# A change to a kernel

A Trainium2 kernel in Tile. Each change is traced through the code before it is run; then its result is given, and at the end why.

## The inputs

From the reference program:

~~~python
D_MODEL = 2048
BATCH = 1
SEQ = 256
DEPTH = 1
D_MIX = D_MODEL
HEAD_DIM = 64
NSA_HEADS = 16
NSA_KV_GROUPS = 2
NSA_REP = NSA_HEADS // NSA_KV_GROUPS
NSA_WIDTH = NSA_HEADS * HEAD_DIM
KV_WIDTH = NSA_KV_GROUPS * HEAD_DIM
CMP_BLOCK = 32
CMP_STRIDE = 16
CMP_HIDDEN = 256
SEL_BLOCK = 64
SEL_TOPK = 16
WINDOW = 512
Q_BLOCK = 128
FORCED_SCORE = 1.0e4
SSM_WIDTH = D_MIX - NSA_WIDTH
SSM_HEADDIM = 64
SSM_HEADS = SSM_WIDTH // SSM_HEADDIM
SSM_GROUPS = 4
SSM_REP = SSM_HEADS // SSM_GROUPS
SSM_STATE = 128
CONV_WIDTH = 4
CHUNK = 256
XBC_WIDTH = SSM_WIDTH + 2 * SSM_GROUPS * SSM_STATE
ROPE_THETA = 500000.0
ROT_DIM = HEAD_DIM // 4
N_EXPERT_GROUPS = 4
EXPERTS_PER_GROUP = 8
N_EXPERTS = N_EXPERT_GROUPS * EXPERTS_PER_GROUP
EXPERT_TOPK = 2
D_EXPERT = 512
MOE_BLOCK = 128
DEEPNORM_ALPHA = (2 * DEPTH) ** 0.25
DEEPNORM_BETA = (8 * DEPTH) ** -0.25
NORM_EPS = 1e-5
PROJ_WIDTHS = (NSA_WIDTH, 6 * KV_WIDTH, 3 * NSA_HEADS, SSM_WIDTH, XBC_WIDTH, SSM_HEADS)
~~~

The reference program's inputs, by name, type and shape:

~~~text
x: float32 [1, 256, 2048]
positions: int32 [1, 256]
w_in: float32 [1, 2048, 4928]
cmp_k_pe: float32 [1, 32, 64]
cmp_k_w1: float32 [1, 2048, 256]
cmp_k_b1: float32 [1, 256]
cmp_k_w2: float32 [1, 256, 64]
cmp_v_pe: float32 [1, 32, 64]
cmp_v_w1: float32 [1, 2048, 256]
cmp_v_b1: float32 [1, 256]
cmp_v_w2: float32 [1, 256, 64]
conv_w: float32 [1, 4, 1, 2048]
conv_b: float32 [1, 2048]
dt_bias: float32 [1, 16]
a_log: float32 [1, 16]
d_skip: float32 [1, 16]
ssm_norm_w: float32 [1, 1024]
w_out: float32 [1, 2048, 2048]
ln1_g: float32 [1, 2048]
ln1_b: float32 [1, 2048]
w_router_group: float32 [1, 2048, 4]
b_router_group: float32 [1, 4]
w_router_expert: float32 [1, 2048, 32]
b_router_expert: float32 [1, 32]
w_gate: float32 [1, 32, 2048, 512]
w_up: float32 [1, 32, 2048, 512]
w_down: float32 [1, 32, 512, 2048]
ln2_g: float32 [1, 2048]
ln2_b: float32 [1, 2048]
~~~

## The kernel

This version passes the check below. Parts that the changes do not touch are left out, as marked.

~~~python
import math
from contextlib import ExitStack
import numpy as np
import concourse.bass as bass
import concourse.tile as tile
from concourse import mybir
from concourse._compat import with_exitstack
F32 = mybir.dt.float32
F32R = mybir.dt.float32r
BF16 = mybir.dt.bfloat16
I32 = mybir.dt.int32
AF = mybir.ActivationFunctionType
OP = mybir.AluOpType
X = mybir.AxisListType.X
PSUM = bass.MemoryType.PSUM
P = 128
T = 256
D = 2048
KT = D // P
NEG = -1.0e30
ALPHA = 2.0 ** 0.25
EPS = 1e-5
TINY = float(np.finfo(np.float32).tiny)
INV_FREQ = (np.float32(500000.0) ** (-np.arange(0, 16, 2, dtype=np.float32) / np.float32(16))).astype(np.float32)
# ... lines 25 to 27 left out
MAGIC = 12582912.0
NE = 32
CAP = 64
FE = 512
NBLK = 7
RAW = (0, 1, 2, 3)
SPLIT = ((4, 5), (6, 7), (8, 9))
XT_HI, XT_LO = (10, 11), (12, 13)
QS = (14, 15)
KS = 16
YN_HI, YN_LO = 17, 18
XBC = (19, 20)
XTOK = (19, 20)
EARLY, CMP = 16, 19
CW1 = ((14, 15), (17, 18))
KHL, QHL = 20, (17, 20)
DXS, U2, ZS = 14, 15, 16
YS_HI, YS_LO = 10, 11
ACC = (12, 13)
HP = (17, 18)
RT = 19
XGS = 19
RING = (20, 14, 16, 15, 21, 22, 0, 1, 2, 3, 8, 9, 4, 5, 6, 7, 10, 11)
OVER = (4, 5, 6, 7)
def bcast_rows(ap, n=P):
    return bass.AP(tensor=ap.tensor, offset=ap.offset, ap=[[0, n]] + [list(d) for d in ap.ap])
@with_exitstack
def block_kernel(ctx: ExitStack, tc: tile.TileContext, I: dict, out: bass.AP):
    nc = tc.nc
    pe, dve, act, pool = nc.tensor, nc.vector, nc.scalar, nc.gpsimd
    consts = ctx.enter_context(tc.tile_pool(name="consts", bufs=1))
    big = ctx.enter_context(tc.tile_pool(name="big", bufs=1))
    ps = ctx.enter_context(tc.tile_pool(name="ps", bufs=1, space=PSUM))
    ctx.enter_context(tc.manual_schedule())
    BANKS = {"acc": 3, "s": 2, "t": 2, "o": 1}
    def bank(tag, name, dt=F32):
        return ps.tile([P, 512], dt, name=name, tag=tag, bufs=BANKS[tag])
    extra = {}
    def slot(i, name, dt=F32):
        if i > 20:
            return extra[0].tile([P, 2048], dt, name=name, tag=f"s{i}")
        return big.tile([P, 2048], dt, name=name, tag=f"s{i}")
    def f(ap):
        return ap.bitcast(F32)
    w_in, w_out = I["w_in"][0], I["w_out"][0]
    x_tok = [slot(XTOK[a], f"xtok{a}") for a in range(2)]
    def load_x(c):
        for a in range(2):
            nc.sync.dma_start(x_tok[a][:, c * 512:(c + 1) * 512], I["x"][0][a * P:(a + 1) * P, c * 512:(c + 1) * 512])
    early = slot(EARLY, "early")
    w_gd = early[:, :KT * 64].rearrange("p (k c) -> p k c", c=64)
    ident = consts.tile([P, P], F32, name="ident")
# ... lines 80 to 83 left out
    fr = fctx.enter_context(tc.tile_pool(name="front", bufs=1))
    wk = fctx.enter_context(tc.tile_pool(name="fwork", bufs=2))
# ... lines 86 to 89 left out
    pos_i = fr.tile([P, 2], I32, name="pos_i")
    nc.scalar.dma_start(pos_i, I["positions"][0].rearrange("(a p) -> p a", p=P))
    posc_i = fr.tile([16, 1], I32, name="posc_i")
# ... lines 93 to 95 left out
    dtb = fr.tile([P, 16], F32, name="dtb")
    nega = fr.tile([P, 16], F32, name="nega")
    dsk = fr.tile([P, 16], F32, name="dsk")
    cw2v = fr.tile([P, 2, 64], F32, name="cw2v")
    off, at = {}, 0
    for n, r in rows:
        off[n] = at
        at += r
    def load_gd(c):
        r = slice(512 * c, 512 * (c + 1))
        nc.sync.dma_start(w_gd[:, 4 * c:4 * c + 4, 0:48], w_in[r, 1792:1840].rearrange("(k p) c -> p k c", p=P))
        nc.sync.dma_start(w_gd[:, 4 * c:4 * c + 4, 48:64], w_in[r, 4912:4928].rearrange("(k p) c -> p k c", p=P))
    def load_small():
        for n, r in rows:
            a = I[n]
            nc.sync.dma_start(prm[off[n]:off[n] + r, :], bass.AP(tensor=a.tensor, offset=a.offset, ap=[[P, r], [1, P]]))
        for j, n in enumerate(("ln1_g", "ln1_b")):
            nc.gpsimd.dma_start(prm2[16 * j:16 * j + 16, :], I[n][0].rearrange("(k p) -> k p", p=P))
        nc.gpsimd.dma_start(dtb, bcast_rows(I["dt_bias"][0]))
        nc.gpsimd.dma_start(nega, bcast_rows(I["a_log"][0]))
        nc.gpsimd.dma_start(dsk, bcast_rows(I["d_skip"][0]))
        nc.gpsimd.dma_start(cw2v, I["cmp_v_w2"][0].rearrange("(k p) c -> p k c", p=P))
        nc.gpsimd.dma_start(ln1[:, 0], I["ln1_g"][0].rearrange("(p k) -> p k", p=P))
        nc.gpsimd.dma_start(ln1[:, 1], I["ln1_b"][0].rearrange("(p k) -> p k", p=P))
    identb = fr.tile([P, P], BF16, name="identb")
    identr = fr.tile([P, P], F32R, name="identr")
    maskb = fr.tile([P, P], BF16, name="maskb")
    dve.memset(maskb, 0.0)
    pool.affine_select(maskb, maskb, pattern=[[-1, P]], compare_op=OP.is_ge, fill=NEG, base=0,
                       channel_multiplier=1)
    sel = fr.tile([P, 2, 64], F32, name="sel")
    dve.memset(sel, 1.0)
    for j in range(2):
        pool.affine_select(sel[:, j], sel[:, j], pattern=[[-2, 64]], compare_op=OP.is_equal, fill=0.0, base=-j,
                           channel_multiplier=1)
    tri = fr.tile([P, T], F32, name="tri")
    dve.memset(tri, 1.0)
    pool.affine_select(tri, tri, pattern=[[1, T]], compare_op=OP.is_ge, fill=0.0, base=0,
                       channel_multiplier=-1)
    cm01 = fr.tile([P, 2, 16], F32, name="cm01")
    dve.memset(cm01, 1.0)
    pool.affine_select(cm01, cm01, pattern=[[P, 2], [-16, 16]], compare_op=OP.is_ge, fill=0.0, base=-31,
                       channel_multiplier=1)
    blockm = fr.tile([P, 8], F32, name="blockm")
    dve.memset(blockm, 1.0)
    pool.affine_select(blockm, blockm, pattern=[[-16, 8]], compare_op=OP.is_ge, fill=0.0, base=0,
                       channel_multiplier=1)
    pool.affine_select(blockm, blockm, pattern=[[16, 8]], compare_op=OP.is_ge, fill=0.0, base=15,
                       channel_multiplier=-1)
    oh2 = early[:64, 1408:1440].rearrange("p (j c) -> p j c", j=2)
    dve.memset(oh2, 1.0)
    for j in range(2):
        pool.affine_select(oh2[:, j], oh2[:, j], pattern=[[-1, 16]], compare_op=OP.is_equal, fill=0.0, base=-32 * j,
                           channel_multiplier=1)
    psel2 = early[:, 1280:1408].rearrange("p (j v c) -> p j v c", j=2, v=2)
    dve.memset(psel2, 1.0)
    for j in range(2):
        pool.affine_select(psel2[:, j], psel2[:, j], pattern=[[-64, 2], [-1, 32]], compare_op=OP.is_equal, fill=0.0,
                           base=-32 * j, channel_multiplier=1)
    psel = fr.tile([P, 2, 32], F32, name="psel")
    dve.tensor_add(psel, psel2[:, 0], psel2[:, 1])
    ones = consts.tile([P, P], F32, name="ones")
    dve.memset(ones, 1.0)
    onesb = consts.tile([P, P], BF16, name="onesb")
    dve.memset(onesb, 1.0)
    strictb = consts.tile([P, P], BF16, name="strictb")
    dve.memset(strictb, 1.0)
    pool.affine_select(strictb, strictb, pattern=[[1, P]], compare_op=OP.is_gt, fill=0.0, base=0,
                       channel_multiplier=-1)
    epsc = consts.tile([P, 1], F32, name="epsc")
    dve.memset(epsc, EPS)
    slots = consts.tile([P, P], F32, name="slots")
    pool.iota(slots, pattern=[[1, P]], base=1, channel_multiplier=0, allow_small_or_imprecise_dtypes=True)
    desc = consts.tile([P, NE], F32, name="desc")
    pool.iota(desc, pattern=[[-1, NE]], base=NE, channel_multiplier=0, allow_small_or_imprecise_dtypes=True)
    bi = consts.tile([P, 8], F32, name="bi")
    pool.iota(bi, pattern=[[1, 8]], base=0, channel_multiplier=0, allow_small_or_imprecise_dtypes=True)
    ln1 = consts.tile([P, 2, KT], F32, name="ln1")
    dve.tensor_copy(identb, ident)
    dve.tensor_copy(identr, ident)
    cmneg = fr.tile([P, 2, 16], F32, name="cmneg")
    dve.tensor_scalar(cmneg, cm01, -1.0, -NEG, op0=OP.add, op1=OP.mult)
    ohr = fr.tile([64, 16], F32R, name="ohr")
    dve.tensor_add(ohr, oh2[:, 0], oh2[:, 1])
# ... lines 180 to 183 left out
    NP = len(pieces)
    raws, splits = {}, {}
    def load(i):
        if i >= NP:
            return
        n, c0, w, k4 = pieces[i]
        src = w_out if n[0] == "o" else w_in
        cols = 256 if n == "a" else 512
        t = slot(RAW[i % 4], f"raw{i}").rearrange("p (k c) -> p k c", k=4)[:, :, :cols]
        nc.sync.dma_start(t, src[k4 * 512:(k4 + 1) * 512, c0:c0 + cols].rearrange("(k p) c -> p k c", p=P))
        raws[i] = t
    def split(i):
        if i >= NP:
            return
        n, c0, w, k4 = pieces[i]
        hi = slot(SPLIT[i % 3][0], "w_hi", F32R).rearrange("p (k c) -> p k c", k=4)
        lo = slot(SPLIT[i % 3][1], "w_lo", F32R).rearrange("p (k c) -> p k c", k=4)
        parts = [(slice(0, 512), raws[i])]
        if n == "a":
            parts = [(slice(0, 256), raws[i]), (slice(256, 320), w_gd[:, 4 * k4:4 * k4 + 4])]
        for s, raw in parts:
            act.copy(hi[:, :, s], raw)
            dve.tensor_tensor(lo[:, :3, s], raw[:, :3], f(hi[:, :3, s]), op=OP.subtract)
            pool.tensor_tensor(lo[:, 3:, s], raw[:, 3:], f(hi[:, 3:, s]), op=OP.subtract)
        splits[i] = hi, lo
        load(i + 4)
    for i in range(4):
        load_x(i)
        load_gd(i)
        load(i)
    xh = [slot(XT_HI[h], f"xh{h}", F32R).rearrange("p (k t) -> p k t", t=T) for h in range(2)]
    xl = [slot(XT_LO[h], f"xl{h}", F32R).rearrange("p (k t) -> p k t", t=T) for h in range(2)]
    def x_t(c):
        for a in range(2):
            pt = bank("t", "p_xt")
            for k in range(4):
                pe.transpose(pt[:, k * P:(k + 1) * P], x_tok[a][:, (4 * c + k) * P:(4 * c + k + 1) * P], ident)
            ptv = pt.rearrange("p (k t) -> p k t", k=4)
            k0 = 4 * (c % 2)
            hi = xh[c // 2][:, k0:k0 + 4, a * P:(a + 1) * P]
            act.copy(hi, ptv)
            dve.tensor_tensor(xl[c // 2][:, k0:k0 + 4, a * P:(a + 1) * P], ptv, f(hi), op=OP.subtract)
    cw1 = []
    def load_cw1():
        for kv, sl in enumerate(CW1):
            src = I["cmp_k_w1" if kv == 0 else "cmp_v_w1"][0].rearrange("(k p) c -> p k c", p=P)
            tl = [slot(s, "cw1").rearrange("p (k c) -> p k c", c=256) for s in sl]
            for h in range(2):
                nc.sync.dma_start(tl[h], src[:, 8 * h:8 * h + 8])
            cw1.append(tl)
    pcol = fr.tile([P, 156], F32, name="pcol")
    cs = fr.tile([P, 2, 2, 8], F32, name="cs")
    csc = fr.tile([16, 1, 2, 8], F32, name="csc")
    def params():
        p_prm = bank("t", "p_prm")
        pe.transpose(p_prm[:, :124], prm, ident[:124, :124])
        pe.transpose(p_prm[:, 124:156], prm2, ident[:32, :32])
        dve.tensor_copy(pcol, p_prm[:, :156])
    def rope_table(tab, pos, n, cols, name):
        pf = fr.tile([n, cols, 1], F32, name=name + "_pf")
        dve.tensor_copy(pf[:, :, 0], pos)
        ang = fr.tile([n, cols, 2, 8], F32, name=name + "_ang")
        for j in range(8):
            dve.tensor_scalar(ang[:, :, :, j], pf.to_broadcast([n, cols, 2]), float(INV_FREQ[j]), None, op0=OP.mult)
        k = fr.tile([n, cols, 2, 8], F32, name=name + "_k")
        dve.tensor_scalar(k[:, :, 0], ang[:, :, 0], 1.0 / (2 * math.pi), 0.25, op0=OP.mult, op1=OP.add)
        dve.tensor_scalar(k[:, :, 1], ang[:, :, 1], 1.0 / (2 * math.pi), None, op0=OP.mult)
        dve.tensor_scalar(k, k, MAGIC, None, op0=OP.add)
        dve.tensor_scalar(k, k, -MAGIC, None, op0=OP.add)
        kf = k.rearrange("p a b c -> p (a b c)")
        af = ang.rearrange("p a b c -> p (a b c)")
        for c in (TWO_PI_1, TWO_PI_2, TWO_PI_3):
            dve.scalar_tensor_tensor(af, kf, -c, af, op0=OP.mult, op1=OP.add)
        dve.tensor_scalar(ang[:, :, 0], ang[:, :, 0], math.pi / 2, None, op0=OP.add)
        dve.tensor_scalar(ang, ang, 3.1415925, -3.1415925, op0=OP.min, op1=OP.max)
        act.activation(tab, ang, AF.Sin)
    def rope(dst, src, cos, sin, tmp):
        x1, x2 = src[..., 0:8], src[..., 8:16]
        dve.tensor_mul(tmp[..., 0:8], x2, sin)
        dve.tensor_mul(tmp[..., 8:16], x1, sin)
        dve.tensor_mul(dst[..., 0:8], x1, cos)
        dve.tensor_mul(dst[..., 8:16], x2, cos)
        dve.tensor_sub(dst[..., 0:8], dst[..., 0:8], tmp[..., 0:8])
        dve.tensor_add(dst[..., 8:16], dst[..., 8:16], tmp[..., 8:16])
    pacc = {}
    yh, yl = {}, {}
    def xk(tl, kt):
        return tl[kt // 8][:, kt % 8]
    def mm(i):
        n, c0, w, k4 = pieces[i]
        hi, lo = splits.pop(i)
        out_proj = n[0] == "o"
        first = k4 % 2 == 0 if out_proj else k4 == 0
        last = k4 % 2 == 1 if out_proj else k4 == 3
        if first:
            pacc[n] = [bank("acc", "p_acc") for _ in range(2)]
        pb = pacc[n]
        if n[0] in "xz":
            for j in range(4):
                dst = pb[j // 2][:, (j % 2) * T:(j % 2 + 1) * T]
                s = slice(j * P, (j + 1) * P)
                for k in range(4):
                    kt = 4 * k4 + k
                    pe.matmul(dst, hi[:, k, s], xk(xh, kt), start=(first and k == 0 and j % 2 == 0), stop=False,
                              skip_group_check=True)
                    pe.matmul(dst, hi[:, k, s], xk(xl, kt), start=False, stop=False, skip_group_check=True)
                    pe.matmul(dst, lo[:, k, s], xk(xh, kt), start=False, stop=(last and k == 3),
                              skip_group_check=True)
        else:
            for a in range(2):
                if a:
                    for fn, args in mid.get(i, []):
                        fn(*args)
                s = slice(a * P, (a + 1) * P)
                dst = pb[a][:, :w]
                for k in range(4):
                    kt = 4 * k4 + k
                    if out_proj:
                        h = n[1]
                        th, tl = yh[h][:, kt % 8, s], yl[h][:, kt % 8, s]
                    else:
                        th, tl = xk(xh, kt)[:, s], xk(xl, kt)[:, s]
                    pe.matmul(dst, th, hi[:, k, :w], start=(first and k == 0), stop=False)
                    pe.matmul(dst, tl, hi[:, k, :w], start=False, stop=False)
                    pe.matmul(dst, th, lo[:, k, :w], start=False, stop=(last and k == 3))
        if last:
            evac(n)
    cmp_ = {}
    gates = fr.tile([P, 2, 16, 3], F32, name="gates")
    dt = fr.tile([P, 2, 16], F32, name="dt")
    v_sb = fr.tile([P, 2, 2, P], F32, name="v_sb")
    khl, qhl = {}, {}
    xbc = {}
    zs_ = {}
    acc = {}
    stats = {}
    def evac(n):
        pb = pacc.pop(n)
        if n == "a":
            cmp_[0] = slot(CMP, "cmp")
            nc.gpsimd.dma_start(cmp_[0][:, 1920:2048].rearrange("p (k c) -> p k c", k=2),
                                I["cmp_k_w2"][0].rearrange("(k p) c -> p k c", p=P))
            kvtok = cmp_[0][:, :512].rearrange("p (a c) -> p a c", a=2)
            for a in range(2):
                act.copy(kvtok[:, a], pb[a][:, 0:256])
                dve.tensor_copy(gates[:, a], pb[a][:, 256:304].rearrange("p (h c) -> p h c", c=3))
                dve.tensor_add(dt[:, a], pb[a][:, 304:320], dtb)
        elif n == "kv":
            for a in range(2):
                p = pb[a].rearrange("p (y v c) -> p y v c", y=2, v=2)
                pk = p[:, :, 0, :].rearrange("p y (g d) -> p y g d", g=2)
                if a == 0:
                    kht = slot(KHL, "khl", F32R).rearrange("p (a u j v d) -> p a u j v d", a=2, u=2, j=4, v=2)
                kr = wk.tile([P, 2, 2, 64], F32, name="kr", tag="w2")
                act.copy(kr, pk)
                dve.tensor_copy(v_sb[:, a], p[:, :, 1, :])
                tmp = wk.tile([P, 2, 2, 16], F32, name="krt", tag="qrt")
# ... lines 341 to 345 left out
                act.copy(kh[:, 0], k4)
                dve.tensor_tensor(kh[:, 1], k4, f(kh[:, 0]), op=OP.subtract)
                khl[a] = kh
        elif n[0] == "q":
            for a in range(2):
                p = pb[a].rearrange("p (h d) -> p h d", d=64)
                if a == 0:
                    qht = slot(QHL[int(n[1])], "qhl", F32R).rearrange("p (a h u d) -> p a h u d", a=2, h=8, u=2)
                qr = wk.tile([P, 8, 64], F32, name="qr", tag="w2")
                act.activation(qr, p, AF.Copy, scale=0.125)
                tmp = wk.tile([P, 8, 16], F32, name="qrt")
                src = wk.tile([P, 8, 16], F32, name="qrs")
                dve.tensor_scalar(src, p[:, :, 0:16], 0.125, None, op0=OP.mult)
                rope(qr, src, cs[:, a, 0:1, :].to_broadcast([P, 8, 8]), cs[:, a, 1:2, :].to_broadcast([P, 8, 8]), tmp)
                qh = qht[:, a]
                act.copy(qh[:, :, 0], qr)
                dve.tensor_tensor(qh[:, :, 1], qr, f(qh[:, :, 0]), op=OP.subtract)
                qhl[n, a] = qh
        elif n[0] == "x":
            q4 = int(n[1])
            if q4 % 2 == 0:
                xbc[q4 // 2] = slot(XBC[q4 // 2], f"xbc{q4 // 2}").rearrange("p (c t) -> p c t", t=T)
            cw0, cb0 = off["conv_w"], off["conv_b"]
            col = lambda r, ct: pcol[:, r + ct:r + ct + 1]
            for b in range(2):
                cts = [4 * q4 + 2 * b + j for j in range(2)]
                src = [pb[b][:, j * T:(j + 1) * T] for j in range(2)]
                dst = [xbc[q4 // 2][:, ct % 8] for ct in cts]
                for j in range(2):
                    act.activation(dst[j], src[j], AF.Identity, scale=col(cw0 + 48, cts[j]), bias=col(cb0, cts[j]))
                for s in (1, 2, 3):
                    for j in range(2):
                        dve.scalar_tensor_tensor(dst[j][:, s:], src[j][:, :T - s], col(cw0 + 16 * (3 - s), cts[j]),
                                                 dst[j][:, s:], op0=OP.mult, op1=OP.add)
        elif n[0] == "z":
            if n == "z0":
                zs_[0] = slot(ZS, "zs").rearrange("p (c t) -> p c t", t=T)
            z0 = 4 * int(n[1])
            for j in range(2):
                act.copy(zs_[0][:, z0 + 2 * j:z0 + 2 * j + 2], pb[j].rearrange("p (c t) -> p c t", t=T))
        else:
            c = int(n[2])
            s = slice(c * 512, (c + 1) * 512)
            for a in range(2):
                if n[1] == "0":
                    dve.scalar_tensor_tensor(acc[a][:, s], acc[a][:, s], ALPHA, pb[a], op0=OP.mult, op1=OP.add)
                else:
                    dve.tensor_add(acc[a][:, s], acc[a][:, s], pb[a])
                    dve.bn_stats(stats[a][:, c], acc[a][:, s])
    dta = fr.tile([P, 2, 16], F32, name="dta")
    nacs = fr.tile([P, 2, 16], F32, name="nacs")
    acr = fr.tile([64, T], F32R, name="acr")
    def gates_dt():
        gf = gates.rearrange("p a h c -> p (a h c)")
        act.activation(gf, gf, AF.Exp, scale=-1.0)
        dve.tensor_scalar(gf, gf, 1.0, None, op0=OP.add)
        dve.reciprocal(gf, gf)
        dneg = fr.tile([P, 2, 16], F32, name="dneg")
        dve.tensor_scalar(dneg, dt, -1.0, None, op0=OP.mult)
        dve.tensor_tensor(dneg, dneg, dt, op=OP.min)
        act.activation(dneg, dneg, AF.Exp)
        act.activation(dneg, dneg, AF.Ln, bias=1.0)
        dve.tensor_scalar(dt, dt, 0.0, None, op0=OP.max)
        dve.tensor_add(dt, dt, dneg)
# ... lines 410 to 413 left out
    def decay_sums():
# ... lines 415 to 423 left out
        zero = wk.tile([64, T], F32, name="zero", tag="w1")
        dve.memset(zero, 0.0)
        dve.tensor_copy(acr, zero)
        act.copy(acr[0:16], pat)
        dve.tensor_tensor(acr[32:48], pat, f(acr[0:16]), op=OP.subtract)
    kb, hidT = {}, {}
    kcr = fr.tile([P, 2, 2, 16], F32R, name="kcr")
    def cmp_blocks(kv):
# ... lines 432 to 441 left out
        dve.memset(kb[kv], 0.0)
        pe0 = off["cmp_k_pe" if kv == 0 else "cmp_v_pe"]
        for g in range(2):
            for hf in range(2):
                src = pc[:, g].rearrange("p (c i) -> p i c", i=8)[:, :, hf:hf + 15]
                dve.tensor_tensor(kb[kv][:, 8 * hf:8 * hf + 8, g, 0:15], src,
                                  pcol[:, pe0 + 8 * hf:pe0 + 8 * hf + 8, None].to_broadcast([P, 8, 15]), op=OP.add)
    def cmp_hidden():
        ph = bank("t", "p_hid")[:, :256]
        for i in range(8):
            for kv in range(2):
                for j in range(2):
                    q = 32 * (2 * kv + j)
                    pe.matmul(ph[q:q + 32], kb[kv][:, 2 * i + j].rearrange("p g c -> p (g c)"),
                              cw1[kv][i // 4][:, (2 * i + j) % 8], start=(i == 0), stop=(i == 7),
                              skip_group_check=True)
        hs = wk.tile([P, 256], F32, name="hs", tag="w1")
        act.copy(hs, ph)
        cmp_[1] = hs
    def cmp_gelu():
# ... lines 462 to 466 left out
        for kv in range(2):
            b0 = off["cmp_k_b1" if kv == 0 else "cmp_v_b1"]
            ht = fr.tile([P, 2, 2, 16], F32, name=f"hidT{kv}")
            for m in range(2):
                act.activation(ht[:, m].rearrange("p g c -> p (g c)"), pt[:, 64 * m + 32 * kv:64 * m + 32 * kv + 32],
                               AF.Gelu_apprx_tanh, bias=pcol[:, b0 + m:b0 + m + 1])
            dve.memset(ht[:, :, :, 15:16], 0.0)
            hidT[kv] = ht
    def cmp_keys():
# ... lines 476 to 482 left out
        tmpc = fr.tile([16, 2, 16], F32, name="kct")
# ... lines 484 to 486 left out
        cmp_[2] = kc2
    def cmp_keys_t():
        kc2 = cmp_[2]
        pkt = bank("t", "p_kct")[:, :32].rearrange("p (g c) -> p g c", g=2)
        for g in range(2):
            pe.transpose(pkt[:, g], kc2[:, g].rearrange("p u d -> p (u d)"), ident[:16, :16])
        dve.tensor_copy(kcr[:, :, 0], pkt)
        dve.tensor_tensor(kcr[:, :, 1], pkt, f(kcr[:, :, 0]), op=OP.subtract)
    vcb, pcT = {}, {}
    def cmp_values_rep(g):
        vcb["rep"] = wk.tile([P, 2, 8, 16], F32, name="rep", tag="w1")
        dve.tensor_copy(vcb["rep"], hidT[1][:, :, g, None, :].to_broadcast([P, 2, 8, 16]))
    def cmp_values(g):
        rep = vcb.pop("rep")
        vcb[g] = fr.tile([P, 8, 64], F32, name="vcb")
        pvc = bank("t", "p_vc")[:, :64]
        for m in range(2):
            pe.matmul(pvc, rep[:, m].rearrange("p r c -> p (r c)"), cw2v[:, m], start=(m == 0), stop=(m == 1))
        dve.tensor_tensor(vcb[g], pvc[:, None, :].to_broadcast([P, 8, 64]),
                          blockm[:, :, None].to_broadcast([P, 8, 64]), op=OP.mult)
    ks_ = {}
    qs = {}
    def keys_t(a):
        if a == 0:
            ks_[0] = slot(KS, "kst", F32R).rearrange("p (h y g t) -> p h y g t", h=2, y=2, g=2)
        for h in range(2):
            pt = bank("t", "p_kt", F32R)
            for j in range(4):
                pe.transpose(pt[:, j * P:(j + 1) * P], khl[a][:, h, j].rearrange("p u d -> p (u d)"), identr)
            (act.copy if h else dve.tensor_copy)(
                ks_[0][:, h, :, :, a * P:(a + 1) * P], f(pt).rearrange("p (y g t) -> p y g t", y=2, g=2))
    def queries_t(half, a):
        if a == 0:
            qs[half] = slot(QS[half], f"qs{half}", F32R).rearrange("p (h t) -> p h t", t=T)
        for j in range(2):
            pt = bank("t", "p_qt", F32R)
            for h in range(4):
                pe.transpose(pt[:, h * P:(h + 1) * P], qhl[f"q{half}", a][:, 4 * j + h].rearrange("p u d -> p (u d)"),
                             identr)
            (act.copy if j else dve.tensor_copy)(
                qs[half][:, 4 * j:4 * j + 4, a * P:(a + 1) * P], f(pt).rearrange("p (h t) -> p h t", h=4))
    def cmp_scores(g):
        for a in range(2):
# ... lines 530 to 533 left out
            sc = wk.tile([P, 8, 16], F32, name="sc", bufs=4)
            dve.tensor_tensor(sc, psc[:, :, 0], cmneg[:, a, None, :].to_broadcast([P, 8, 16]), op=OP.add)
            dve.tensor_tensor(sc, sc, psc[:, :, 1], op=OP.add)
            mx = wk.tile([P, 8], F32, name="scm")
            dve.reduce_max(mx, sc, axis=X)
            dve.tensor_tensor(sc, sc, mx[:, :, None].to_broadcast([P, 8, 16]), op=OP.subtract)
            act.activation(sc, sc, AF.Exp)
            dve.tensor_tensor(sc, sc, cm01[:, a, None, :].to_broadcast([P, 8, 16]), op=OP.mult)
            sm = wk.tile([P, 8], F32, name="scs")
# ... lines 543 to 549 left out
    def cmp_probs_t(g):
        pt = bank("t", "p_pct")
        for a in range(2):
            pe.transpose(pt[:, a * P:(a + 1) * P], scs[g, a].rearrange("p h c -> p (h c)"), ident)
        pcT[g] = fr.tile([P, T], F32, name="pcT")
        act.copy(pcT[g], pt[:, :T])
    PR, PT = {}, {}
    def scores(h):
        g, hh = h // 8, h % 8
        pr = wk.tile([P, 2, 2, T], F32, name="pr")
        nm = wk.tile([P, 2, 2], F32, name="nm")
        sm = wk.tile([P, 2, 2], F32, name="sm")
        for a in (1, 0):
# ... lines 563 to 569 left out
            for y in range(2):
                act.activation(pr[:, a, y, :nk], pS[:, y, :nk], AF.Exp, bias=nm[:, a, y:y + 1],
                               accum_out=sm[:, a, y:y + 1])
        dve.reciprocal(sm, sm)
# ... lines 574 to 579 left out
    def probs_t(h):
        pr = PR.pop(h)
        PT[h] = wk.tile([P, 2, 384], F32, name="pT")
        for y in range(2):
            pt = bank("t", "p_pt")[:, :384]
            pe.transpose(pt[:, 0:P], pr[:, 0, y, 0:P], ident)
            pe.transpose(pt[:, P:2 * P], pr[:, 1, y, 0:P], ident)
            pe.transpose(pt[:, 2 * P:3 * P], pr[:, 1, y, P:2 * P], ident)
            (act.copy if y else dve.tensor_copy)(PT[h][:, y], pt)
    def heads_out(hp):
        g, hq = hp // 4, hp % 4
# ... lines 591 to 594 left out
        for y in range(2):
            for u in range(2):
                pe.matmul(po[64 * u:64 * u + 64, :], v_sb[:, 0, y, 64 * g:64 * g + 64], PT[2 * hp + u][:, y, 0:256],
                          start=(y == 0), stop=False, skip_group_check=True)
            for u in range(2):
                pe.matmul(po[64 * u:64 * u + 64, P:], v_sb[:, 1, y, 64 * g:64 * g + 64],
                          PT[2 * hp + u][:, y, 256:384], start=False, stop=False, skip_group_check=True)
        pe.matmul(po, vcb[g][:, 2 * hq:2 * hq + 2].rearrange("p h d -> p (h d)"), pcT[g], start=False, stop=True,
                  skip_group_check=True)
        act.copy(yh["0"][:, hp], po)
        dve.tensor_tensor(yl["0"][:, hp], po, f(yh["0"][:, hp]), op=OP.subtract)
    ssm = {}
    def xbc_silu():
        for h in (0, 1):
            v = xbc[h].rearrange("p c t -> p (c t)")
            act.activation(v, v, AF.Silu)
    def xs_t(j, a):
        if j == 0 and a == 0:
            ssm["dxs"] = slot(DXS, "dxs").rearrange("p (a h d) -> p a h d", a=2, d=64)
            ssm["u2"] = slot(U2, "u2").rearrange("p (c t) -> p c t", t=T)
        pt = bank("t", "p_xs")
        for i in range(4):
            pe.transpose(pt[:, i * P:(i + 1) * P], xbc[0][:, 4 * j + i, a * P:(a + 1) * P], ident)
        dve.tensor_tensor(ssm["dxs"][:, a, 8 * j:8 * j + 8], pt.rearrange("p (h d) -> p h d", d=64),
                          dt[:, a, 8 * j:8 * j + 8, None].to_broadcast([P, 8, 64]), op=OP.mult)
    def decays(i):
        g = i // 2
        if i % 2 == 0:
            pcb = bank("t", "p_cb")[:, :384]
            pe.matmul(pcb[:, :T], xbc[1][:, g, 0:P], xbc[1][:, 4 + g], start=True, stop=True)
            pe.matmul(pcb[:, T:], xbc[1][:, g, P:], xbc[1][:, 4 + g, P:], start=True, stop=True)
            cbm = wk.tile([P, 384], F32, name="cbm", tag="pT")
            dve.tensor_mul(cbm[:, :T], pcb[:, :T], tri)
            dve.tensor_mul(cbm[:, T:], pcb[:, T:], tri[:, :P])
            ssm["cbm"] = cbm
        par = bank("s", "p_ar").rearrange("p (u t) -> p u t", u=2)
        for u in range(2):
            h = 2 * i + u
            pe.matmul(par[:, u], ohr[:, h:h + 1].to_broadcast([64, P]), acr, start=True, stop=True)
        dc = wk.tile([P, 2, 384], F32, name="dc", tag="pr")
        for u in range(2):
            h = 2 * i + u
            dve.tensor_scalar(dc[:, u, :T], par[:, u], nacs[:, 0, h:h + 1], 0.0, op0=OP.subtract, op1=OP.min)
            dve.tensor_scalar(dc[:, u, T:], par[:, u, P:], nacs[:, 1, h:h + 1], 0.0, op0=OP.subtract, op1=OP.min)
        act.activation(dc, dc, AF.Exp)
        for u in range(2):
            dve.tensor_tensor(dc[:, u], dc[:, u], ssm["cbm"], op=OP.mult)
        ssm["dc", i] = dc
    def heads_y(i):
        dc, dxs, u2 = ssm.pop(("dc", i)), ssm["dxs"], ssm["u2"]
        py = bank("o", "p_y")[:, :T]
        for u in range(2):
# ... lines 647 to 650 left out
                      skip_group_check=True)
        for u in range(2):
            r = slice(64 * u, 64 * u + 64)
            dve.scalar_tensor_tensor(u2[r, i], xbc[0][r, i], dsk[r, 2 * i + u:2 * i + u + 1], py[r, :],
                                     op0=OP.mult, op1=OP.add)
    def z_silu():
        z = zs_[0].rearrange("p c t -> p (c t)")
        act.activation(z, z, AF.Silu)
        u2 = ssm["u2"].rearrange("p c t -> p (c t)")
        for j in range(4):
            s = slice(512 * j, 512 * j + 512)
            dve.tensor_mul(u2[:, s], u2[:, s], z[:, s])
    def group_norm(g):
        u2 = ssm["u2"]
        if g == 0:
            yh["1"] = slot(YS_HI, "ys_hi", F32R).rearrange("p (c t) -> p c t", t=T)
            yl["1"] = slot(YS_LO, "ys_lo", F32R).rearrange("p (c t) -> p c t", t=T)
        sq = wk.tile([P, 2, T], F32, name="sq", tag="w2")
        act.activation(sq, u2[:, 2 * g:2 * g + 2], AF.Square)
        pv = bank("t", "p_var")[:, :T]
        for n in range(2):
            pe.matmul(pv, ones, sq[:, n], start=(n == 0), stop=(n == 1))
        rs = wk.tile([P, T], F32, name="rs", tag="w1")
        act.activation(rs, pv, AF.Sqrt, scale=1.0 / 256.0, bias=epsc)
        dve.reciprocal(rs, rs)
        nw0 = off["ssm_norm_w"]
        for i in (2 * g, 2 * g + 1):
            dve.scalar_tensor_tensor(u2[:, i], u2[:, i], pcol[:, nw0 + i:nw0 + i + 1], rs, op0=OP.mult, op1=OP.mult)
            act.copy(yh["1"][:, i], u2[:, i])
            dve.tensor_tensor(yl["1"][:, i], u2[:, i], f(yh["1"][:, i]), op=OP.subtract)
    def reload_x():
        for a in range(2):
            acc[a] = slot(ACC[a], f"acc{a}")
            nc.gpsimd.dma_start(acc[a], I["x"][0][a * P:(a + 1) * P])
            stats[a] = consts.tile([P, 4, 6], F32, name=f"st{a}")
    rt = {}
    def load_router():
        t = slot(RT, "rt")
        rt["w"] = t[:, :576].rearrange("p (k c) -> p k c", c=36)
        rt["at"] = [t[:, 576 + 512 * j:1088 + 512 * j].rearrange("p (k t) -> p k t", k=4) for j in range(2)]
        rt["bw"] = t[:, 1600:1672].rearrange("p (v c) -> p v c", v=2)
        rt["cw"] = t[:, 1672:1744].rearrange("p (v c) -> p v c", v=2)
        rt["b"] = t[:, 1744:1780]
        nc.gpsimd.dma_start(rt["w"][:, :, 0:4], I["w_router_group"][0].rearrange("(k p) c -> p k c", p=P))
        nc.gpsimd.dma_start(rt["w"][:, :, 4:36], I["w_router_expert"][0].rearrange("(k p) c -> p k c", p=P))
        nc.gpsimd.dma_start(rt["b"][:, 0:4], bcast_rows(I["b_router_group"][0]))
        nc.gpsimd.dma_start(rt["b"][:, 4:36], bcast_rows(I["b_router_expert"][0]))
    def router_weights():
        tmp = slot(RT + 1, "rtt")[:, :576].rearrange("p (k c) -> p k c", c=36)
        pool.tensor_tensor(tmp, rt["w"], pcol[:, 140:156, None].to_broadcast([P, KT, 36]), op=OP.mult)
        dve.tensor_reduce(rt["bw"][:, 1], tmp.rearrange("p k c -> p c k"), axis=X, op=OP.add)
        pool.tensor_tensor(rt["w"], rt["w"], pcol[:, 124:140, None].to_broadcast([P, KT, 36]), op=OP.mult)
        dve.tensor_reduce(rt["bw"][:, 0], rt["w"].rearrange("p k c -> p c k"), axis=X, op=OP.add)
    def router_sums():
        pw = bank("t", "p_rw")[:, :72]
        pe.matmul(pw, ones, rt["bw"].rearrange("p v c -> p (v c)"), start=True, stop=True)
        dve.tensor_scalar(rt["cw"][:, 0], pw[:, :36], -1.0, None, op0=OP.mult)
        dve.tensor_tensor(rt["cw"][:, 1], pw[:, 36:], rt["b"], op=OP.add)
    def sums_t(c, a):
        pt = bank("t", "p_at")
        for k in range(4):
            pe.transpose(pt[:, k * P:(k + 1) * P], acc[a][:, c * 512 + k * P:c * 512 + (k + 1) * P], ident)
        act.copy(rt["at"][a], pt.rearrange("p (k t) -> p k t", k=4))
    def router(c, a):
        if c == 0 and a == 0:
            rt["lg"] = bank("s", "p_lg")[:, :72].rearrange("p (a c) -> p a c", a=2)
        for k in range(4):
            pe.matmul(rt["lg"][:, a], rt["at"][a][:, k], rt["w"][:, 4 * c + k],
                      start=(c == 0 and k == 0 and a == 0), stop=(c == 3 and k == 3), skip_group_check=True)
    fill, mid = {}, {}
    def at_mid(i, fn, *args):
        mid.setdefault(i, []).append((fn, args))
    def at_piece(i, fn, *args):
        fill.setdefault(i, []).append((fn, args))
    at_piece(0, x_t, 1)
    at_piece(1, x_t, 2)
    at_piece(2, x_t, 3)
    at_piece(2, load_cw1)
    at_piece(2, rope_table, cs, pos_i, P, 2, "cs")
    at_piece(3, rope_table, csc, posc_i, 16, 1, "csc")
    at_piece(3, params)
    at_piece(4, cmp_blocks, 0)
    at_piece(5, cmp_blocks, 1)
    at_piece(5, gates_dt)
    at_piece(8, cmp_hidden)
    at_piece(9, cmp_gelu)
    at_piece(9, keys_t, 0)
    at_piece(9, cmp_values_rep, 0)
    at_piece(10, cmp_keys)
    at_piece(10, cmp_values, 0)
    at_piece(11, keys_t, 1)
    at_piece(11, cmp_keys_t)
    at_piece(11, decay_sums)
    at_piece(12, queries_t, 0, 0)
    at_piece(13, queries_t, 0, 1)
    at_piece(14, cmp_scores, 0)
    at_piece(16, cmp_probs_t, 0)
    at_piece(17, queries_t, 1, 0)
    at_piece(19, queries_t, 1, 1)
    at_piece(20, cmp_scores, 1)
    at_piece(24, cmp_values_rep, 1)
    for h in range(16):
        at_piece(16 + h, probs_t, h)
        if h % 2:
            at_piece(17 + h, heads_out, h // 2)
    at_piece(25, cmp_values, 1)
    at_piece(25, cmp_probs_t, 1)
    for h in range(16):
        at_piece(14 + h, scores, h)
    at_piece(32, xbc_silu)
    for j in range(2):
        for a in range(2):
            at_piece(33 + j, xs_t, j, a)
    for i in range(8):
        at_piece(34 + i, decays, i)
        at_piece(36 + i, heads_y, i)
    at_piece(39, reload_x)
    at_piece(43, z_silu)
    for g in range(4):
        at_piece(44 + g, group_norm, g)
    at_piece(45, load_router)
    at_piece(48, router_weights)
    at_mid(50, router_sums)
    for c in range(3):
        for a in range(2):
            at_mid(50 + 2 * c, sums_t, c, a)
            at_mid(51 + 2 * c, router, c, a)
    wgate, wup, wdown = I["w_gate"][0], I["w_up"][0], I["w_down"][0]
    items = []
    for pr in range(NE // 2):
        for nm, src in (("g", wgate), ("u", wup)):
            items += [(nm, src, 2 * pr + u, q) for q in range(4) for u in range(2)]
        items += [("d", wdown, 2 * pr + u, c) for c in range(4) for u in range(2)]
    items += [("row", "ln2_g"), ("row", "ln2_b")]
    ring = {"next": 0, "tiles": {}}
    def ring_load(n=1):
        for i in range(ring["next"], min(ring["next"] + n, len(items))):
            it = items[i]
            t = slot(RING[i % len(RING)], "w" + it[0])
            if it[0] == "row":
                nc.sync.dma_start(t, bcast_rows(I[it[1]][0]))
                ring["tiles"][it] = t
                continue
            nm, src, e, q = it
            if nm == "d":
                t = t.rearrange("p (f d) -> p f d", f=4)
                nc.sync.dma_start(t, src[e].rearrange("(p f) d -> p f d", p=P)[:, :, q * 512:(q + 1) * 512])
            else:
                nc.sync.dma_start(t, src[e].rearrange("(p q k) f -> p q (k f)", p=P, q=4)[:, q])
                t = t.rearrange("p (k f) -> p k f", f=FE)
            ring["tiles"][nm, e, q] = t
# ... lines 802 to 806 left out
    for i in range(NP):
        split(i + 2)
        mm(i)
        for fn, args in fill.get(i, []):
            fn(*args)
        if i == 50:
            fctx.close()
            extra[0] = ctx.enter_context(tc.tile_pool(name="extra", bufs=1))
            mo = ctx.enter_context(tc.tile_pool(name="moe", bufs=1))
            mw = ctx.enter_context(tc.tile_pool(name="mwork", bufs=1))
            gb1 = mo.tile([8, 512], F32, name="gb1")
# ... lines 818 to 825 left out
    def norm_stats(a, st):
        mv = mo.tile([P, 2], F32, name=f"mv{a}")
        dve.bn_aggr(mv, st)
        rstd = mo.tile([P, 1], F32, name=f"rstd{a}")
        act.activation(rstd, mv[:, 1:2], AF.Sqrt, bias=epsc)
        dve.reciprocal(rstd, rstd)
        return mv, rstd
    lg = mo.tile([P, 2, 36], F32, name="lg")
    ms = [norm_stats(0, stats[0])]
    for a in range(2):
        sums_t(3, a)
    for a in range(2):
        router(3, a)
    hv = [hpm[a].rearrange("p k q -> p q k") for a in range(2)]
    av = [acc[a].rearrange("p (q k) -> p q k", k=KT) for a in range(2)]
    ms.append(norm_stats(1, stats[1]))
    for a in range(2):
        mv, rstd = ms[a]
        dve.scalar_tensor_tensor(lg[:, a], rt["cw"][:, 0], mv[:, 0:1], rt["lg"][:, a], op0=OP.mult, op1=OP.add)
    for a in range(2):
        mv, rstd = ms[a]
        dve.scalar_tensor_tensor(lg[:, a], lg[:, a], rstd, rt["cw"][:, 1], op0=OP.mult, op1=OP.add)
    for a in range(2):
        mv, rstd = ms[a]
        nmr = mo.tile([P, 1], F32, name=f"nmr{a}")
        dve.scalar_tensor_tensor(nmr, mv[:, 0:1], -1.0, rstd, op0=OP.mult, op1=OP.mult)
        ms[a] += (nmr,)
    for c in range(4):
        for a in range(2):
            mv, rstd, nmr = ms[a]
            act.activation(hv[a][:, :, 4 * c:4 * c + 4], av[a][:, :, 4 * c:4 * c + 4], AF.Identity, scale=rstd, bias=nmr)
    RES = {}
    def res_rows(j, tag="acc"):
        RES[j] = bank(tag, "p_row")
        pe.matmul(RES[j], ident[:8, j:j + 1].to_broadcast([8, P]), gb1, start=True, stop=True)
    def residual(j):
        p = RES.pop(j)
        c = j % 4
        for a in range(2):
            s = slice(512 * c, 512 * c + 512)
            if j < 4:
                dve.tensor_tensor(acc[a][:, s].rearrange("p (q k) -> p q k", k=KT),
                                  hpm[a].rearrange("p k q -> p q k")[:, 32 * c:32 * c + 32],
                                  p.rearrange("p (q k) -> p q k", k=KT), op=OP.mult)
            else:
                dve.tensor_tensor(acc[a][:, s], acc[a][:, s], p, op=OP.add)
    for j in range(2):
        res_rows(j)
    def small_t(name, shape, dt_=F32):
        return mo.tile([P] + list(shape), dt_, name=name)
# ... lines 876 to 908 left out
    R = small_t("R", [2, NE])
    dve.scalar_tensor_tensor(R, prk[:, 0:2], 1.0, Mb, op0=OP.add, op1=OP.mult)
    SEL, SW = {}, {}
    def one_hots(pr):
        S = mw.tile([P, 2, P], F32, name="S", bufs=2)
        for a in range(2):
            for u in range(2):
                dve.tensor_scalar(S[:, a, 64 * u:64 * u + 64], slots[:, :CAP], R[:, a, 2 * pr + u:2 * pr + u + 1], None,
                                  op0=OP.is_equal)
        SEL[pr] = S
    def gather(dst, S, c):
        pg = bank("t", "p_g")
        for k in range(4):
# ... lines 922 to 931 left out
    def weights_t(pr):
        S = SEL.pop(pr)
        for a in range(2):
            for u in range(2):
                s = slice(64 * u, 64 * u + 64)
                dve.tensor_scalar(S[:, a, s], S[:, a, s], wt[:, a, 2 * pr + u:2 * pr + u + 1], None, op0=OP.mult)
        pt = bank("o", "p_sw")[:, :T]
        for a in range(2):
            pe.transpose(pt[:, a * P:(a + 1) * P], S[:, a], ident)
        swT = mw.tile([P, T], F32, name="swT")
        act.copy(swT, pt)
        SW[pr] = swT
    def combine(swT, ys, c, fin=None):
        s = slice(c * 512, (c + 1) * 512)
        for a in range(2):
            pc = bank("acc", "p_co")
            pe.matmul(pc, swT[:, a * P:(a + 1) * P], ys, start=True, stop=True)
            dve.tensor_add(acc[a][:, s], acc[a][:, s], pc)
            if fin:
                dve.bn_stats(fin[a][:, c], acc[a][:, s])
# ... lines 952 to 1001 left out
        dve.tensor_scalar(base, base, float(P), float(CAP), op0=OP.mult, op1=OP.add)
    st2 = {a: mo.tile([P, 4, 6], F32, name=f"st2{a}") for a in range(2)}
# ... lines 1004 to 1008 left out
    LASTP = NE // 2 - 1
# ... lines 1010 to 1015 left out
    for pr in range(NE // 2):
# ... lines 1017 to 1031 left out
        am = mw.tile([P, FE], F32, name="am")
# ... lines 1033 to 1043 left out
        aT = mw.tile([P, 4, P], F32, name="aT")
# ... lines 1045 to 1047 left out
        for c in range(4):
# ... lines 1049 to 1055 left out
            ys = mw.tile([P, 512], F32, name="ys", bufs=2)
# ... lines 1057 to 1066 left out
    with tc.For_i(0, nblk, 1) as b:
        e = nc.values_load(tabi[0:1, bass.ds(b, 1)], engines=[mybir.EngineType.SP], min_val=0, max_val=NE - 1)
        indb = ov.tile([P, NE], F32, name="indb")
        dve.tensor_copy(indb, ind[:, bass.ds(b, 1), :].rearrange("p o e -> p (o e)"))
        baseb = ov.tile([P, 1], F32, name="baseb")
        dve.tensor_copy(baseb, base[:, bass.ds(b, 1)])
        S = ov.tile([P, 2, P], F32, name="oS", tag="S", bufs=2)
        rs = ov.tile([P, 2, 2], F32, name="ors")
        for a in range(2):
            t1 = ov.tile([P, NE], F32, name="ot1")
# ... lines 1077 to 1090 left out
        swT = ov.tile([P, T], F32, name="oswT", tag="swT")
# ... lines 1092 to 1094 left out
        for src, pp in ((wgate, pg), (wup, pu)):
# ... lines 1096 to 1103 left out
        am = ov.tile([P, FE], F32, name="oam", tag="am")
# ... lines 1105 to 1109 left out
        aT = ov.tile([P, 4, P], F32, name="oaT", tag="aT")
        act.copy(aT, pt.rearrange("p (q s) -> p q s", q=4))
        for c in range(4):
# ... lines 1113 to 1118 left out
            ys = ov.tile([P, 512], F32, name="oys", tag="ys", bufs=2)
# ... lines 1120 to 1123 left out
    for a in range(2):
        mv, rstd = ms[a]
        nm2 = mo.tile([P, 1], F32, name=f"nm2{a}")
# ... lines 1127 to 1133 left out
_INS = ['x', 'positions', 'w_in', 'cmp_k_pe', 'cmp_k_w1', 'cmp_k_b1', 'cmp_k_w2', 'cmp_v_pe', 'cmp_v_w1',
# ... lines 1135 to 1137 left out
def kernel(**inputs):
# ... lines 1139 to 1142 left out
    for name in _INS:
        a = np.ascontiguousarray(inputs[name])
        arrays["in_" + name] = a
        aps[name] = nc.dram_tensor("in_" + name, a.shape, mybir.dt.from_np(a.dtype), kind="ExternalInput").ap()
    out = nc.dram_tensor("out", (1, T, D), F32, kind="ExternalOutput").ap()
# ... lines 1148 to 1152 left out
~~~

## The check

Each version is built for the chip and then run in the instruction-level simulator with its race detector on. The run must end, and the outputs must be finite and agree with the reference within bounds. A version can fail by a data race, a semaphore race, a deadlock, NaN or inf, wrong values, a read of memory that it has not written, or a refusal by the build. The simulator fills memory that was never written with NaN and refuses most reads of bytes that still belong to an earlier tile. Tile gives a tile its slot at its first write; tiles of one tag take their slots in the order in which the code first writes them, while other ready work may be reordered; a deadlock over slots is found when the kernel is built.

## Change 1, to the kernel above

~~~diff
--- before.py
+++ after.py
@@ -203,8 +203,9 @@
             parts = [(slice(0, 256), raws[i]), (slice(256, 320), w_gd[:, 4 * k4:4 * k4 + 4])]
         for s, raw in parts:
             act.copy(hi[:, :, s], raw)
-            dve.tensor_tensor(lo[:, :3, s], raw[:, :3], f(hi[:, :3, s]), op=OP.subtract)
-            pool.tensor_tensor(lo[:, 3:, s], raw[:, 3:], f(hi[:, 3:, s]), op=OP.subtract)
+            nd = 3 if i < 8 else 2
+            dve.tensor_tensor(lo[:, :nd, s], raw[:, :nd], f(hi[:, :nd, s]), op=OP.subtract)
+            pool.tensor_tensor(lo[:, nd:, s], raw[:, nd:], f(hi[:, nd:, s]), op=OP.subtract)
         splits[i] = hi, lo
         load(i + 4)
     for i in range(4):
@@ -280,6 +281,9 @@
         pb = pacc[n]
         if n[0] in "xz":
             for j in range(4):
+                if j == 2:
+                    for fn, args in mid.get(i, []):
+                        fn(*args)
                 dst = pb[j // 2][:, (j % 2) * T:(j % 2 + 1) * T]
                 s = slice(j * P, (j + 1) * P)
                 for k in range(4):
@@ -317,6 +321,18 @@
     zs_ = {}
     acc = {}
     stats = {}
+    def conv(q4, b, p):
+        cw0, cb0 = off["conv_w"], off["conv_b"]
+        col = lambda r, ct: pcol[:, r + ct:r + ct + 1]
+        cts = [4 * q4 + 2 * b + j for j in range(2)]
+        src = [p[:, j * T:(j + 1) * T] for j in range(2)]
+        dst = [xbc[q4 // 2][:, ct % 8] for ct in cts]
+        for j in range(2):
+            act.activation(dst[j], src[j], AF.Identity, scale=col(cw0 + 48, cts[j]), bias=col(cb0, cts[j]))
+        for s in (1, 2, 3):
+            for j in range(2):
+                dve.scalar_tensor_tensor(dst[j][:, s:], src[j][:, :T - s], col(cw0 + 16 * (3 - s), cts[j]),
+                                         dst[j][:, s:], op0=OP.mult, op1=OP.add)
     def evac(n):
         pb = pacc.pop(n)
         if n == "a":
@@ -365,18 +381,8 @@
             q4 = int(n[1])
             if q4 % 2 == 0:
                 xbc[q4 // 2] = slot(XBC[q4 // 2], f"xbc{q4 // 2}").rearrange("p (c t) -> p c t", t=T)
-            cw0, cb0 = off["conv_w"], off["conv_b"]
-            col = lambda r, ct: pcol[:, r + ct:r + ct + 1]
-            for b in range(2):
-                cts = [4 * q4 + 2 * b + j for j in range(2)]
-                src = [pb[b][:, j * T:(j + 1) * T] for j in range(2)]
-                dst = [xbc[q4 // 2][:, ct % 8] for ct in cts]
-                for j in range(2):
-                    act.activation(dst[j], src[j], AF.Identity, scale=col(cw0 + 48, cts[j]), bias=col(cb0, cts[j]))
-                for s in (1, 2, 3):
-                    for j in range(2):
-                        dve.scalar_tensor_tensor(dst[j][:, s:], src[j][:, :T - s], col(cw0 + 16 * (3 - s), cts[j]),
-                                                 dst[j][:, s:], op0=OP.mult, op1=OP.add)
+            conv(q4, 0, pb[0])
+            at_mid(17 + 4 * q4 + 3, conv, q4, 1, pb[1])
         elif n[0] == "z":
             if n == "z0":
                 zs_[0] = slot(ZS, "zs").rearrange("p (c t) -> p c t", t=T)
@@ -604,10 +610,9 @@
         act.copy(yh["0"][:, hp], po)
         dve.tensor_tensor(yl["0"][:, hp], po, f(yh["0"][:, hp]), op=OP.subtract)
     ssm = {}
-    def xbc_silu():
-        for h in (0, 1):
-            v = xbc[h].rearrange("p c t -> p (c t)")
-            act.activation(v, v, AF.Silu)
+    def xbc_silu(h):
+        v = xbc[h].rearrange("p c t -> p (c t)")
+        act.activation(v, v, AF.Silu)
     def xs_t(j, a):
         if j == 0 and a == 0:
             ssm["dxs"] = slot(DXS, "dxs").rearrange("p (a h d) -> p a h d", a=2, d=64)
@@ -660,18 +665,24 @@
         for j in range(4):
             s = slice(512 * j, 512 * j + 512)
             dve.tensor_mul(u2[:, s], u2[:, s], z[:, s])
-    def group_norm(g):
+    def norm_squares(g):
         u2 = ssm["u2"]
         if g == 0:
             yh["1"] = slot(YS_HI, "ys_hi", F32R).rearrange("p (c t) -> p c t", t=T)
             yl["1"] = slot(YS_LO, "ys_lo", F32R).rearrange("p (c t) -> p c t", t=T)
-        sq = wk.tile([P, 2, T], F32, name="sq", tag="w2")
-        act.activation(sq, u2[:, 2 * g:2 * g + 2], AF.Square)
+        ssm["sq", g] = wk.tile([P, 2, T], F32, name="sq", tag="w2")
+        act.activation(ssm["sq", g], u2[:, 2 * g:2 * g + 2], AF.Square)
+    def norm_var(g):
+        sq = ssm.pop(("sq", g))
         pv = bank("t", "p_var")[:, :T]
         for n in range(2):
             pe.matmul(pv, ones, sq[:, n], start=(n == 0), stop=(n == 1))
         rs = wk.tile([P, T], F32, name="rs", tag="w1")
         act.activation(rs, pv, AF.Sqrt, scale=1.0 / 256.0, bias=epsc)
+        ssm["rs", g] = rs
+    def group_norm(g):
+        u2 = ssm["u2"]
+        rs = ssm.pop(("rs", g))
         dve.reciprocal(rs, rs)
         nw0 = off["ssm_norm_w"]
         for i in (2 * g, 2 * g + 1):
@@ -732,32 +743,33 @@
     at_piece(4, cmp_blocks, 0)
     at_piece(5, cmp_blocks, 1)
     at_piece(5, gates_dt)
-    at_piece(8, cmp_hidden)
-    at_piece(9, cmp_gelu)
+    at_mid(9, cmp_hidden)
     at_piece(9, keys_t, 0)
-    at_piece(9, cmp_values_rep, 0)
-    at_piece(10, cmp_keys)
-    at_piece(10, cmp_values, 0)
-    at_piece(11, keys_t, 1)
-    at_piece(11, cmp_keys_t)
-    at_piece(11, decay_sums)
+    at_mid(10, cmp_gelu)
+    at_piece(10, keys_t, 1)
+    at_piece(10, cmp_values_rep, 0)
+    at_mid(11, cmp_keys)
+    at_mid(12, decay_sums)
+    at_mid(12, cmp_values, 0)
     at_piece(12, queries_t, 0, 0)
-    at_piece(13, queries_t, 0, 1)
-    at_piece(14, cmp_scores, 0)
-    at_piece(16, cmp_probs_t, 0)
+    at_mid(13, cmp_keys_t)
+    at_mid(13, queries_t, 0, 1)
+    at_mid(14, cmp_scores, 0)
     at_piece(17, queries_t, 1, 0)
+    at_mid(18, cmp_probs_t, 0)
     at_piece(19, queries_t, 1, 1)
-    at_piece(20, cmp_scores, 1)
-    at_piece(24, cmp_values_rep, 1)
+    at_mid(21, cmp_scores, 1)
+    at_mid(24, cmp_values_rep, 1)
+    at_mid(25, cmp_values, 1)
+    at_mid(26, cmp_probs_t, 1)
     for h in range(16):
         at_piece(16 + h, probs_t, h)
         if h % 2:
             at_piece(17 + h, heads_out, h // 2)
-    at_piece(25, cmp_values, 1)
-    at_piece(25, cmp_probs_t, 1)
     for h in range(16):
         at_piece(14 + h, scores, h)
-    at_piece(32, xbc_silu)
+    at_mid(32, xbc_silu, 0)
+    at_mid(33, xbc_silu, 1)
     for j in range(2):
         for a in range(2):
             at_piece(33 + j, xs_t, j, a)
@@ -767,14 +779,17 @@
     at_piece(39, reload_x)
     at_piece(43, z_silu)
     for g in range(4):
-        at_piece(44 + g, group_norm, g)
+        at_mid(44 + g, norm_squares, g)
+        at_mid(45 + g, norm_var, g)
+        at_mid(46 + g, group_norm, g)
     at_piece(45, load_router)
     at_piece(48, router_weights)
     at_mid(50, router_sums)
     for c in range(3):
         for a in range(2):
-            at_mid(50 + 2 * c, sums_t, c, a)
-            at_mid(51 + 2 * c, router, c, a)
+            at_piece(50 + 2 * c, sums_t, c, a)
+        for a in range(2):
+            at_mid(52 + 2 * c if c < 2 else 55, router, c, a)
     wgate, wup, wdown = I["w_gate"][0], I["w_up"][0], I["w_down"][0]
     items = []
     for pr in range(NE // 2):
~~~

### Trace

1. The hunks, in order.
 - `split`: the low-part subtract is divided at `nd`, 3 for i < 8 and 2 after. It touches `lo`, `raw` and `hi`, on VectorE and GpSimd.
 - `mm`, "x"/"z" branch: mid functions now run at `j == 2`.
 - `conv` is factored out. `evac` runs b = 0 and queues b = 1 with `at_mid(17 + 4 * q4 + 3, ...)`. It touches acc banks and `xbc`.
 - `xbc_silu(h)` is done per half.
 - `group_norm` becomes `norm_squares`, `norm_var` and `group_norm`. It touches tags w2 and w1, a "t" bank, `u2`, `yh["1"]` and `yl["1"]`.
 - Schedule: the compressed-attention functions move to mids.
 - Schedule: silu moves to mids 32 and 33, and the norms to mids 44+g, 45+g and 46+g.
 - Schedule: `sums_t` moves to pieces 50, 52 and 54, and `router` to mids 52, 54 and 55.

2. Piece numbering. The lines that build `pieces` are left out, so it is derived from the printed uses.
 - The widths give a, kv, q0, q1, x0..x3, z0 and z1, ten names of four k4 steps each: pieces 0..39.
 - The output projection has four column blocks and two halves of two k4 steps: 16 pieces, 40..55.
 - `conv` is queued at 20 + 4·q4, which agrees with x0 ending at 19.
 - `reload_x` at piece 39 feeds o0. Before the change `group_norm(3)` at piece 47 was the last writer of `yh["1"]`, so o1 cannot begin its full reads earlier.
 - The old `at_mid(50 + 2 * c, sums_t, c, a)` needs block c of `acc` complete at piece 49 + 2c, so o1 block c is pieces 48 + 2c and 49 + 2c.
 - `first = k4 % 2 == 0` puts k4 = 2 at piece 48 and k4 = 3 at piece 49.

3. `split`. At i = 8 VectorE writes `lo[:, :2, s]` and GpSimd writes `lo[:, 2:, s]`; together they cover k = 0..3. At i = 7 the cover is 0..2 and 3. All operands are SBUF, so GpSimd's lack of PSUM access does not matter. Closed.

4. Could the deferred `conv` starve the three acc banks?
 - Two banks per group give a = 0,1; kv = 2,0; q0 = 1,2; q1 = 0,1; x0 = 2,0; x1 = 1,2.
 - At piece 20, j = 0,1 write bank 1, freed by q1's evacuation. The mid then reads bank 0 of x0, and j = 2 writes bank 2, already read by `conv(q4, 0, pb[0])`.
 - x2 takes 0,1. Bank 0 was read at mid 20, and bank 1 at x1's evacuation in piece 23.
 - x3 takes 2,0 and z0 takes 1,2. Bank 1 was read at mid 28, and bank 2 at piece 31.
 - The last `conv(3, 1, ...)` runs in mid 32, behind `xbc_silu(0)`, which touches only `xbc[0]`. `xbc_silu(1)` follows in mid 33.
 - `evac(31)` appends to `mid[32]` before `mm(32)` reads it. Closed by `at_mid(17 + 4 * q4 + 3, conv, q4, 1, pb[1])`.

5. Does a mid between j = 1 and j = 2 upset an open accumulation? The Trainium skill's PSUM page says a first matmul clears bits over its own 2 KiB bank and written quadrants. The mids write "t" or "s" banks, while the open group sits in acc banks, so the clear does not reach it. Closed.

6. Compressed attention.
 - `cmp_hidden` at mid 9 finishes with slots 14, 15, 17 and 18 before q0's evacuation writes 17 at piece 11 and `queries_t(0, 0)` writes 14 at piece 12.
 - `cmp_gelu` at mid 10 sets `hidT[1]` before `cmp_values_rep` at piece 10.
 - `cmp_keys_t` at mid 13 precedes `cmp_scores(0)` at mid 14. `cmp_probs_t(0)` and `cmp_values(0)` come before `heads_out(0)` at piece 18.
 - For g = 1, mids 24, 25 and 26 come before `heads_out(4)` at piece 26.
 - `rep` (w1) now stays live across `cmp_keys` and `decay_sums`, where `zero` also takes w1. With two buffers the printed tiles fit. Lines of those bodies are left out, so this stays open and carries little weight.

7. The norm pipeline, written out from the registration loop:
 - mid 44: squares(0).
 - mid 45: var(0), squares(1).
 - mid 46: norm(0), var(1), squares(2).
 - mid 47: norm(1), var(2), squares(3).
 - mid 48: norm(2), var(3).
 - mid 49: norm(3).

 Tags: each `sq` is consumed before the next is allocated, and each `rs` is finished before the next `norm_var`. `z_silu` at piece 43 precedes mid 44. No slot trouble.

8. Are the chunks of `yh["1"]` written before o1 reads them? `group_norm(g)` writes chunks 2g and 2g+1, through `act.copy(yh["1"][:, i], u2[:, i])`.
 - Piece 48, k4 = 2: kt = 8..11, so `kt % 8` = 0..3. Chunks 0,1 come at mid 46 and 2,3 at mid 47. Fine.
 - Piece 49, k4 = 3: kt = 12..15, so `kt % 8` = 4..7. Chunks 4,5 come at mid 48. Chunks 6,7 come at mid 49, and the position of that mid matters.

9. Inside `mm(49)` the mids run under `if a:` with a = 1. The a = 0 pass is already emitted by then, including `yh[h][:, kt % 8, s]` and `yl[h][:, kt % 8, s]` for k = 2 and 3, columns 0..127 of chunks 6 and 7. Those are passed to `pe.matmul(dst, th, hi[:, k, :w], ...)`. Their only writer is `group_norm(3)`, which is issued after them.
 - Could dependency tracking delay the read? Tile orders accesses as traced: a later write is held behind an earlier read. The tracking makes the write wait for the matmul and cannot make the matmul wait for the write.
 - Could an earlier write have filled the bytes? `slot(YS_HI, ...)` and `slot(YS_LO, ...)` make fresh tiles in slots 10 and 11 at g = 0. Norms 0..2 write chunks 0..5 only. Chunks 6 and 7 still hold slot 10's and 11's transposed x from `xh` tiles 0 and 1.
 - The a = 1 pass reads after the mid and is fine; the a = 0 pass is not.

10. Remaining places.
 - `sums_t(0)` at piece 50 follows the evacuation at 49, and `router(0)` at mid 52 reads `rt["at"]` before `sums_t(1)` overwrites it at piece 52.
 - Block 2 is complete at 53, transposed at piece 54 and used at mid 55. `sums_t(3, a)` then follows the loop. `router_weights` at 48 precedes `router_sums` at mid 50. Closed.

11. Weighing. The w1 question rests on unseen lines. Step 9 rests on printed arithmetic: `at_mid(46 + g, group_norm, g)` with g = 3 lands at mid 49, half a piece too late for the a = 0 rows of piece 49. The fault is on every schedule, because traced order fixes read before write. It is a read of bytes that the new tile has not written and that still hold an earlier tile's data, which the simulator refuses before any values are compared. The forecast is a stale or unwritten read.

Verdict before the run: it reads memory that it has not written, or goes out of bounds (chance of passing: 4 in 100).

### Result

The version read memory that it had not written, or went out of bounds.

~~~text
RuntimeError: Attempt to read data for sbuf tensor ys_hi_3648 (id: 337) accessed memory that's potentially conflicting with
  - xh0_162 (line 69, id: 38)
~~~

## Trying a fix

Step 9 found it. `ys_hi_3648` (id 337) is `yh["1"]` in slot 10; `xh0_162` (line 69, id 38) is that slot's earlier tile. `group_norm(3)`, queued by `at_mid(46 + g, group_norm, g)`, needs to finish being issued before `mm(49)` starts.

~~~diff
--- before.py
+++ after.py
@@ -782,5 +782,5 @@
         at_mid(44 + g, norm_squares, g)
         at_mid(45 + g, norm_var, g)
-        at_mid(46 + g, group_norm, g)
+        at_piece(45 + g, group_norm, g)
     at_piece(45, load_router)
     at_piece(48, router_weights)
~~~

`group_norm(3)` now follows `mm(48)`, so chunks 6 and 7 of both tiles precede every read in `mm(49)`. Each norm still follows its `norm_var` in mid 45 + g and precedes the next, so at most one `rs` is live. The three-stage split stays. The failed run got through the build, which weighs against slot deadlocks; later router placements and left-out lines remain the risk. Chance of passing: 92 in 100.

The patched version passed the check.

The run confirms that issuing all four norms before `mm(49)` removes the refused read; the patched version was not run on a chip. The patch cures the fault. It gives up only the placement of `group_norm` in mids: each call moves to the end of the piece before, and the three-stage split stays. Moving g = 0..2 as well was not tested apart from g = 3. The printed code shows no other place to mend.

## Why change 1 failed

The deciding rule is Tile's traced order: the write that is traced later waits for the earlier read, never the reverse. The fault comes from the order in which `mm` issues its passes and runs the mids under `if a:`.

Before the change, `at_piece(44 + g, group_norm, g)` ended at piece 47, ahead of `mm(48)`, and that protected these reads.

A chip would be harmed (not run): old `xh0` data, and through `yl["1"]` in slot 11 old `xh1` data, would enter the first 512 columns of the output projection for tokens 0..127, and the normalisation, router and expert stages that take `acc` would carry it on.

The trace in hindsight. The forecast was right. Step 9 decided it, with step 8 supplying the chunk numbers and step 7 the position of `group_norm(3)`. Step 2 derived the piece numbering from printed uses because the lines building `pieces` are left out, and the result agrees with it. Step 5's claim about the banks that mids write covers `cmp_scores`, `cmp_gelu`, `cmp_keys` and `decay_sums`, whose bodies are partly left out. Step 6 left the w1 buffers open; the patched version keeps those mids and passed, so under the simulator that doubt is settled. The trace named no second fault, and the run of the patched version showed none.

To carry over. When a producer moves into a hook in the middle of a consumer's loop, list which chunks the passes before the hook read and require each to be written earlier; check the last producer against the first piece that reads its chunks.
